# Moving the stick-breaking decode's cross-partition suffix sums to another PSUM bank and revising the row-transpose wait that guards that bank

A Trainium2 kernel in raw Bass, reviewed for correctness before it was run.

## The reference

~~~python
import jax, jax.numpy as jnp
from jax import lax
import numpy as np
D_MODEL = 1024
BATCH = 1
SEQ = 1024
DEPTH = 2
DEC_BATCH = 8
DEC_SEQ = 8
PAST_LEN = 4096
PAGE_SIZE = 128
HEAD_DIM = 64
H_RET = 6
H_SB = 5
H_FOX = 5
D_RET = H_RET * HEAD_DIM
D_SB = H_SB * HEAD_DIM
D_FOX = H_FOX * HEAD_DIM
D_MIX = D_RET + D_SB + D_FOX
IN_WIDTHS = (D_RET, D_RET, D_RET, D_RET, D_SB, D_SB, D_SB, D_SB, D_FOX, D_FOX, D_FOX, D_FOX, H_FOX)
IN_COLS = 4 * D_MIX + H_FOX
PLE_DIM = 256
Q_BLOCK = 128
RET_CHUNK = 128
ROPE_BASE = 10000.0
EPS = 1e-6
kernel_name = "hymba_retention_stickbreak_fox_step"
F32 = jnp.float32
def rms_norm(x, g):
    xf = x.astype(F32)
    y = xf * lax.rsqrt(jnp.mean(xf * xf, axis=-1, keepdims=True) + EPS)
    return (y * g.astype(F32)).astype(x.dtype)
def group_norm_heads(x, g):
    xf = x.astype(F32)
    mu = jnp.mean(xf, axis=-1, keepdims=True)
    var = jnp.mean(jnp.square(xf - mu), axis=-1, keepdims=True)
    y = (xf - mu) * lax.rsqrt(var + EPS)
    return (y * g.astype(F32).reshape(x.shape[2], x.shape[3])).astype(x.dtype)
def heads(a, h):
    return a.reshape(a.shape[0], a.shape[1], h, HEAD_DIM)
def rotary(x, pos):
    half = HEAD_DIM // 2
    inv = ROPE_BASE ** (-jnp.arange(half, dtype=F32) / half)
    ang = pos.astype(F32)[:, None] * inv[None, :]
    cos = jnp.cos(ang)[None, :, None, :]
    sin = jnp.sin(ang)[None, :, None, :]
    xf = x.astype(F32)
    x1, x2 = xf[..., :half], xf[..., half:]
    return jnp.concatenate([x1 * cos - x2 * sin, x1 * sin + x2 * cos], axis=-1).astype(x.dtype)
def to_blocks(a, blk):
    b, t = a.shape[0], a.shape[1]
    return jnp.moveaxis(a.reshape(b, t // blk, blk, *a.shape[2:]), 1, 0)
def from_blocks(a):
    a = jnp.moveaxis(a, 0, 1)
    return a.reshape(a.shape[0], a.shape[1] * a.shape[2], *a.shape[3:])
def retention(q, k, v, s0):
    h = q.shape[2]
    t = q.shape[1]
    blk = min(RET_CHUNK, t)
    log_g = jnp.log1p(-jnp.exp2(-5.0 - jnp.arange(h, dtype=F32)))
    i = jnp.arange(blk, dtype=F32)
    diff = i[:, None] - i[None, :]
    dmask = jnp.where(diff[None] >= 0,
                      jnp.exp(jnp.maximum(diff, 0.0)[None] * log_g[:, None, None]), 0.0)
    q_dec = jnp.exp((i + 1.0)[:, None] * log_g[None, :])
    k_dec = jnp.exp((blk - 1.0 - i)[:, None] * log_g[None, :])
    c_dec = jnp.exp(blk * log_g)
    def step(s, inp):
        qc, kc, vc = inp
        sc = jnp.einsum('bihd,bjhd->bhij', qc, kc) * dmask[None]
        inner = jnp.einsum('bhij,bjhe->bihe', sc, vc)
        cross = jnp.einsum('bihd,bhde->bihe', qc, s) * q_dec[None, :, :, None]
        s_new = s * c_dec[None, :, None, None] + jnp.einsum('bjhd,bjhe->bhde', kc * k_dec[None, :, :, None], vc)
        return s_new, inner + cross
    s_fin, out = lax.scan(step, s0.astype(F32), (to_blocks(q, blk), to_blocks(k, blk), to_blocks(v, blk)))
    return from_blocks(out), s_fin
def stick_breaking(q, k, v, q_pos, k_pos):
    blk = min(Q_BLOCK, q.shape[1])
    scale = HEAD_DIM ** -0.5
    def one(args):
        qb, pb = args
        z = (jnp.einsum('bthd,bshd->bhts', qb, k) * scale).astype(F32)
        mask = k_pos[None, :] < pb[:, None]
        ln1m = jnp.where(mask, jax.nn.log_sigmoid(-z), 0.0)
        rc = lax.cumsum(ln1m, axis=3, reverse=True)
        excl = jnp.concatenate([rc[..., 1:], jnp.zeros_like(rc[..., :1])], axis=-1)
        a = jnp.where(mask, jnp.exp(jax.nn.log_sigmoid(z) + excl), 0.0)
        return jnp.einsum('bhts,bshd->bthd', a.astype(v.dtype), v)
    out = lax.map(one, (to_blocks(q, blk), q_pos.reshape(-1, blk)))
    return from_blocks(out)
def forgetting_attention(q, k, v, q_pos, k_pos, c_q, c_k):
    blk = min(Q_BLOCK, q.shape[1])
    scale = HEAD_DIM ** -0.5
    ck = jnp.transpose(c_k, (0, 2, 1))[:, :, None, :]
    def one(args):
        qb, pb, cb = args
        s = (jnp.einsum('bthd,bshd->bhts', qb, k) * scale).astype(F32)
        s = s + jnp.transpose(cb, (0, 2, 1))[..., None] - ck
        mask = k_pos[None, :] <= pb[:, None]
        p = jax.nn.softmax(jnp.where(mask, s, -jnp.inf), axis=-1)
        return jnp.einsum('bhts,bshd->bthd', p.astype(v.dtype), v)
    out = lax.map(one, (to_blocks(q, blk), q_pos.reshape(-1, blk), to_blocks(c_q, blk)))
    return from_blocks(out)
def mixer(h, q_pos, ret_s0, sb_pk, sb_pv, fox_pk, fox_pv, fox_plogf,
          w_in, b_f, g_ret_gn, g_fox_q, g_fox_k, w_out):
    b, t, _ = h.shape
    proj = h @ w_in
    splits = np.cumsum(IN_WIDTHS)[:-1].tolist()
    (q_r, k_r, v_r, g_r, q_s, k_s, v_s, g_s, q_f, k_f, v_f, g_f, f_logit) = jnp.split(proj, splits, axis=-1)
    qr = rotary(heads(q_r, H_RET), q_pos)
    kr = rotary(heads(k_r, H_RET), q_pos) * (HEAD_DIM ** -0.5)
    o_r, s_new = retention(qr, kr, heads(v_r, H_RET), ret_s0)
    o_r = group_norm_heads(o_r.astype(h.dtype), g_ret_gn).reshape(b, t, D_RET)
    ks_new, vs_new = heads(k_s, H_SB), heads(v_s, H_SB)
    past = sb_pk.shape[1]
    k_pos = jnp.arange(past + t, dtype=jnp.int32)
    ks_all = jnp.concatenate([sb_pk.astype(ks_new.dtype), ks_new], axis=1)
    vs_all = jnp.concatenate([sb_pv.astype(vs_new.dtype), vs_new], axis=1)
    o_s = stick_breaking(heads(q_s, H_SB), ks_all, vs_all, q_pos, k_pos).reshape(b, t, D_SB)
    qf = rms_norm(heads(q_f, H_FOX), g_fox_q)
    kf_new = rms_norm(heads(k_f, H_FOX), g_fox_k)
    vf_new = heads(v_f, H_FOX)
    logf_new = jax.nn.log_sigmoid((f_logit + b_f).astype(F32))
    kf_all = jnp.concatenate([fox_pk.astype(kf_new.dtype), kf_new], axis=1)
    vf_all = jnp.concatenate([fox_pv.astype(vf_new.dtype), vf_new], axis=1)
    logf_all = jnp.concatenate([fox_plogf.astype(F32), logf_new], axis=1)
    c_all = lax.cumsum(logf_all, axis=1)
    o_f = forgetting_attention(qf, kf_all, vf_all, q_pos, k_pos, c_all[:, -t:], c_all).reshape(b, t, D_FOX)
    o = jnp.concatenate([o_r * jax.nn.silu(g_r), o_s * jax.nn.silu(g_s), o_f * jax.nn.silu(g_f)], axis=-1)
    return (o @ w_out, s_new, ks_new, vs_new, kf_new, vf_new, logf_new)
def per_layer_embed(x, p, w_pe, g_pe, w_pg):
    gate = jax.nn.sigmoid((rms_norm(x, g_pe) @ w_pg).astype(F32)).astype(x.dtype)
    return x + (p @ w_pe) * gate
def gather_pages(pool, page_table):
    g = pool[page_table]
    return g.reshape(g.shape[0], g.shape[1] * g.shape[2], *g.shape[3:])
def setup_inputs(seed: int = 0) -> dict:
    key = jax.random.key(seed)
    ks = jax.random.split(key, 24)
    n_pages = PAST_LEN // PAGE_SIZE
    used = DEC_BATCH * n_pages
    n_pool = used + max(1, used // 4)
    perm = jax.random.permutation(ks[0], n_pool)
    page_table = perm[:used].reshape(DEC_BATCH, n_pages).astype(jnp.int32)
    nrm = jax.random.normal
    return {
        "x_prompt": nrm(ks[1], (BATCH, SEQ, D_MODEL), F32),
        "x_sample": nrm(ks[2], (DEC_BATCH, DEC_SEQ, D_MODEL), F32),
        "state_ret": 0.3 * nrm(ks[3], (DEPTH, DEC_BATCH, H_RET, HEAD_DIM, HEAD_DIM), F32),
        "cache_sb_k": nrm(ks[4], (DEPTH, n_pool, PAGE_SIZE, H_SB, HEAD_DIM), F32),
        "cache_sb_v": nrm(ks[5], (DEPTH, n_pool, PAGE_SIZE, H_SB, HEAD_DIM), F32),
        "cache_fox_k": nrm(ks[6], (DEPTH, n_pool, PAGE_SIZE, H_FOX, HEAD_DIM), F32),
        "cache_fox_v": nrm(ks[7], (DEPTH, n_pool, PAGE_SIZE, H_FOX, HEAD_DIM), F32),
        "cache_fox_logf": jax.nn.log_sigmoid(3.0 + nrm(ks[8], (DEPTH, n_pool, PAGE_SIZE, H_FOX), F32)),
        "page_table": page_table,
        "p_prompt": nrm(ks[9], (DEPTH, BATCH, SEQ, PLE_DIM), F32),
        "p_sample": nrm(ks[10], (DEPTH, DEC_BATCH, DEC_SEQ, PLE_DIM), F32),
        "g_norm": 1.0 + 0.05 * nrm(ks[11], (DEPTH, D_MODEL), F32),
        "w_in": nrm(ks[12], (DEPTH, D_MODEL, IN_COLS), F32) * D_MODEL ** -0.5,
        "b_f": jax.random.uniform(ks[13], (DEPTH, H_FOX), F32, 1.0, 5.0),
        "g_ret_gn": 1.0 + 0.05 * nrm(ks[14], (DEPTH, D_RET), F32),
        "g_fox_q": 1.0 + 0.05 * nrm(ks[15], (DEPTH, HEAD_DIM), F32),
        "g_fox_k": 1.0 + 0.05 * nrm(ks[16], (DEPTH, HEAD_DIM), F32),
        "w_out": nrm(ks[17], (DEPTH, D_MIX, D_MODEL), F32) * D_MIX ** -0.5,
        "w_pe": nrm(ks[18], (DEPTH, PLE_DIM, D_MODEL), F32) * PLE_DIM ** -0.5,
        "g_pe": 1.0 + 0.05 * nrm(ks[19], (DEPTH, D_MODEL), F32),
        "w_pg": nrm(ks[20], (DEPTH, D_MODEL, D_MODEL), F32) * D_MODEL ** -0.5,
    }
def reference(x_prompt, x_sample, state_ret, cache_sb_k, cache_sb_v, cache_fox_k, cache_fox_v,
              cache_fox_logf, page_table, p_prompt, p_sample,
              g_norm, w_in, b_f, g_ret_gn, g_fox_q, g_fox_k, w_out, w_pe, g_pe, w_pg):
    bp, tp = x_prompt.shape[0], x_prompt.shape[1]
    ts = x_sample.shape[1]
    past_len = page_table.shape[1] * PAGE_SIZE
    pos_p = jnp.arange(tp, dtype=jnp.int32)
    pos_s = past_len + jnp.arange(ts, dtype=jnp.int32)
    dt = x_prompt.dtype
    zero_ret = jnp.zeros((bp, H_RET, HEAD_DIM, HEAD_DIM), F32)
    empty_sb = jnp.zeros((bp, 0, H_SB, HEAD_DIM), dt)
    empty_fox = jnp.zeros((bp, 0, H_FOX, HEAD_DIM), dt)
    empty_logf = jnp.zeros((bp, 0, H_FOX), F32)
    y_p, y_s = x_prompt, x_sample
    rs_p, rs_s, skp, svp, sks, svs = [], [], [], [], [], []
    fkp, fvp, flp, fks, fvs, fls = [], [], [], [], [], []
    for i in range(DEPTH):
        w = (w_in[i], b_f[i], g_ret_gn[i], g_fox_q[i], g_fox_k[i], w_out[i])
        m, s_new, k1, v1, k2, v2, l2 = mixer(rms_norm(y_p, g_norm[i]), pos_p, zero_ret,
                                             empty_sb, empty_sb, empty_fox, empty_fox, empty_logf, *w)
        y_p = per_layer_embed(y_p + m, p_prompt[i], w_pe[i], g_pe[i], w_pg[i])
        rs_p.append(s_new); skp.append(k1); svp.append(v1); fkp.append(k2); fvp.append(v2); flp.append(l2)
        m, s_new, k1, v1, k2, v2, l2 = mixer(
            rms_norm(y_s, g_norm[i]), pos_s, state_ret[i],
            gather_pages(cache_sb_k[i], page_table), gather_pages(cache_sb_v[i], page_table),
            gather_pages(cache_fox_k[i], page_table), gather_pages(cache_fox_v[i], page_table),
            gather_pages(cache_fox_logf[i], page_table), *w)
        y_s = per_layer_embed(y_s + m, p_sample[i], w_pe[i], g_pe[i], w_pg[i])
        rs_s.append(s_new); sks.append(k1); svs.append(v1); fks.append(k2); fvs.append(v2); fls.append(l2)
    st = lambda lst: jnp.stack(lst, axis=0)
    return (y_p, y_s, st(rs_p), st(rs_s), st(skp), st(svp), st(sks), st(svs),
            st(fkp), st(fvp), st(flp), st(fks), st(fvs), st(fls))
_drawn_inputs = setup_inputs
def setup_inputs(seed=0):
    import zlib
    import numpy as np
    out = dict(_drawn_inputs(seed))
    spreads = {}
    factors = {'cache_fox_logf': 3.857, 'g_ret_gn': 2.69, 'g_fox_q': 8.0, 'g_pe': 4.871}
    for name, (base, spread) in spreads.items():
        noise = np.random.default_rng([zlib.crc32(name.encode()), seed]).standard_normal(out[name].shape)
        drawn = base * np.exp(spread * noise) if base else spread * noise
        out[name] = __import__('jax').numpy.asarray(drawn.astype(out[name].dtype))
    for name, factor in factors.items():
        out[name] = (out[name] * factor).astype(out[name].dtype)
    return out
~~~

## The kernel before

This version failed with a data race:

~~~text
PsumBankConflict: PSUM bank conflict (core 0): DVE READ(ps) and the earlier PE WRITE(ps) both use PSUM bank 4, partitions 0-31, and nothing orders them: the earlier instruction is PE instruction #1989 and engine DVE is only synchronized with PE instructions through #1974. Two engines may not access one 2048-byte PSUM bank within the same 32-partition quadrant at the same time, reads included and whether or not their bytes overlap (here partitions 0-127 on PE and 0-127 on DVE): the bank is one single-ported RAM per partition and the hardware does not arbitrate. On trn2 the NEFF runs to completion and NRT reports TRAINIUM_NC_ERROR_TYPE_PSUM_COLLISION (NRT_EXEC_COMPLETED_WITH_ERR, code 1004), a colliding read can return corrupted data and a colliding Activation or DVE write is mostly dropped; measured for every pairing of a PE write, an Activation read or write and a DVE read or write in one block, clean across quadrants and across banks. Order the two with a semaphore wait, or put them on different banks. (neuron-cc's scheduler fences such pairs, in a pass concourse does not run; Tile serializes the accesses to each PSUM bank.)
Prior Instruction I-5645 :  PE Matmult out=[dt.float32@ps_set+2192:[[4096, 128], [9, 40], [1, 8]]] in=[dt.float32@branch_set+12884:[[15520, 128], [33, 40], [4, 8]], dt.float32@C_set+128:[[2606, 128], [1, 128]]] start_tensor_calc=False stop_tensor_calc=True tile_size=(128, 128) tile_position=(0, 0)  update:S[expo_ready_sb]++1
[cut]
~~~

Parts that the change does not touch are left out, as marked.

~~~python
from contextlib import ExitStack
import numpy as np
import concourse.bass as bass
from concourse import mybir
F32 = mybir.dt.float32
BF16 = mybir.dt.bfloat16
I32 = mybir.dt.int32
ALU = mybir.AluOpType
ACT = mybir.ActivationFunctionType
AX = mybir.AxisListType.X
P = 128
D = 1024
KC = D // P
SEQ = 1024
NT = SEQ // P
SAMPLE = NT
TILES = NT + 1
DEPTH = 2
SEQS, NEW = 8, 8
ROWS = SEQS * NEW
HD = 64
HR, HA = 6, 5
DR, DA = HR * HD, HA * HD
PAGES = 32
PAST = PAGES * P
PLE = 256
EPS = 1e-6
NEG = -1e30
PG8 = 8
GROUPS = PAGES // PG8
QUAD = 4
QUADS = PAGES // QUAD
HI = HA * NEW
SLOT = PAGES + 1
QP = HR // 2
SEG_NAMES = ["rq", "rk", "rv", "rg", "sv", "sg", "sq", "sk", "fg", "fq", "fk", "fv"]
IN_RET = ("sv", "sg")
SEG_COL = dict(rq=0, rk=DR, rv=2 * DR, rg=3 * DR, sq=4 * DR, sk=4 * DR + DA, sv=4 * DR + 2 * DA,
               sg=4 * DR + 3 * DA, fq=4 * DR + 4 * DA, fk=4 * DR + 5 * DA, fv=4 * DR + 6 * DA,
               fg=4 * DR + 7 * DA)
SEG_W = {s: DR if s[0] == "r" else DA for s in SEG_NAMES}
SEG_W["fg"] = DA + HA
ALL_SEGS = SEG_NAMES + ["out0", "out1", "pg0", "pe0", "pg1", "pe1"]
DVE_EVACUATES = {"rq", "rk", "rg", "sg", "fg", "out0", "out1", "pe0", "pe1"}
TURNED = {"rq": TILES, "rk": TILES, "sq": NT, "sk": NT, "fq": NT, "fk": NT}
W_OF = {seg: (0 if seg in ("fq", "fv") else 1 if seg == "fk" else i % 2) for i, seg in enumerate(ALL_SEGS)}
GATE_AT = {"rg": 0, "sg": DR, "fg": DR + DA}
X_LOADS = [(0, 1), (1, 3), (3, 5), (5, NT), (NT, TILES)]
LOAD_OF = [next(i for i, (a, b) in enumerate(X_LOADS) if a <= t < b) for t in range(TILES)]
# ... lines 50 to 64 left out
ATT_FILL = {}
# ... lines 66 to 79 left out
def tables():
# ... lines 81 to 85 left out
    pos[:, :NT] = r[:, None] + P * np.arange(NT)[None, :]
    pos[:, SAMPLE] = PAST + r % NEW
    ang = pos[:, :, None].astype(np.float32) * inv.astype(np.float32)[None, None, :]
    ang = ang.astype(np.float64)
    b, k = r // NEW, r % NEW
    pair_head = 2 * np.arange(QP)[None, :] + (r // HD)[:, None]
    t = {}
    t["ident"] = np.eye(P)
    t["earlier"] = j < i
    t["negones"] = -np.ones((P, P))
    t["ones"] = np.ones((P, P))
    t["neg_upto"] = -1.0 * (j <= i)
    page_of = QUAD * (r % QUADS) + r // 32
    t["later_page"] = (j // QUADS % 4 == i // QUADS % 4) & (page_of[:, None] > page_of[None, :])
    t["neg_upto_new"] = (-1.0 * ((j // NEW == i // NEW) & (j <= i)))[:, :ROWS]
    t["cos"] = np.concatenate([np.cos(ang), np.cos(ang)], -1)
    t["sin"] = np.concatenate([-np.sin(ang), np.sin(ang)], -1)
    t["row_grow"] = np.exp((r[:, None] + 1.0 - P) * log_g)
    t["key_decay"] = np.exp((P - 1.0 - r[:, None]) * log_g) / 8
    t["row_grow_new"] = np.exp((k[:, None] + 1.0 - NEW) * log_g)
    t["key_decay_new"] = np.exp((NEW - 1.0 - k[:, None]) * log_g) / 8
    t["chunk_decay"] = np.exp(P * log_g)[pair_head]
    t["chunk_decay_new"] = np.exp(NEW * log_g)[pair_head]
    t["upto"] = j <= i
    t["upto_new"] = ((j // NEW == i // NEW) & (j <= i))[:, :ROWS]
    t["by_row"] = (r[:, None] % 32 == np.arange(NEW)[None, :])
    t["own_seq"] = b[:, None] == np.arange(SEQS)[None, :]
    t["before"] = i < j
    t["after_neg"] = np.where(i > j, NEG, 0.0)
    q = np.arange(NEW)[None, None, :]
    same = b[:, None, None] == np.arange(SEQS)[None, :, None]
    t["new_neg_sb"] = np.where(same & (k[:, None, None] < q), 0.0, NEG)
    t["new_neg_fox"] = np.where(same & (k[:, None, None] <= q), 0.0, NEG)
    return {n: np.asarray(v, np.float32).reshape(P, -1) for n, v in t.items()}
def table_places():
    at, places = 0, {}
    for name, v in tables().items():
        places[name] = (at, v.shape[1])
        at += v.shape[1]
    return places, at
STORES = 2 + QP + TILES + 2 + TILES
BLOCKS = 5 * GROUPS
SLOTS = 8
BY_ACT = 4
DVE_BLOCKS = (2, 3, 11, 13, 15, 17, 19)
PV_ROUNDS = [[(0, 0), (1, 0), (2, 0), (3, 0)], [(4, 0), (1, 1), (2, 1), (3, 1)], [(0, 1), (4, 1), (2, 2), (3, 2)],
             [(0, 2), (1, 2), (4, 2), (3, 3)], [(0, 3), (1, 3), (2, 3), (4, 3)]]
DECODE_STEPS = {"sb": 5, "fox": 5}
OTHERS = 144
def taken(engine_blocks, b, n):
    if n < 0:
        b, n = b - 1, n + BLOCKS
    return b * len(engine_blocks) + sum(m <= n for m in engine_blocks)
def is_first(b):
    return isinstance(b, int) and b == 0
ACT_BLOCKS = tuple(n for n in range(BLOCKS) if n not in DVE_BLOCKS)
class Steps:
    def __init__(self, eng, sem):
        self.eng, self.sem, self.n, self.base = eng, sem, 0, 0
    def __call__(self, ins):
        self.n += 1
        ins.then_inc(self.sem, 1)
        self.eng.wait_ge(self.sem, self.base + self.n)
    def turn(self, b, per, first):
        self.base, self.n = b * per + first, 0
def step_program(nc, x_prompt, x_sample, state_ret, cache_sb_k, cache_sb_v, cache_fox_k,
                 cache_fox_v, cache_fox_logf, page_table, p_prompt, p_sample, g_norm, w_in, b_f,
                 g_ret_gn, g_fox_q, g_fox_k, w_out, w_pe, g_pe, w_pg, consts,
                 y_prompt, y_sample, rs_prompt, rs_sample, sbk_prompt, sbv_prompt, sbk_sample,
                 sbv_sample, foxk_prompt, foxv_prompt, foxl_prompt, foxk_sample, foxv_sample,
                 foxl_sample):
    n_pool = cache_sb_k.shape[1]
    residual_dram = nc.dram_tensor("residual_scratch", (TILES * P, D), F32, kind="Internal").ap()
    decoded_dram = nc.dram_tensor("decoded_scratch", (2, ROWS, DA), F32, kind="Internal").ap()
    places, n_consts = table_places()
    with ExitStack() as ctx:
        def sb(name, shape, dt=F32):
            return ctx.enter_context(nc.sbuf_tensor(name, shape, dt))
        def sem(name):
            return ctx.enter_context(nc.semaphore(name))
        xT = sb("xT", [P, KC, SEQ + ROWS])
        O = sb("O", [P, TILES, D])
        W = [sb(f"W{i}", [P, KC, 512]) for i in range(2)]
        C = sb("C", [P, n_consts])
        reset = sb("reset", [P, HI * SLOT], BF16)
        pages = sb("pages", [1, SEQS * PAGES], I32)
        page_rows = sb("page_rows", [P, 2], I32)
        gT = sb("gT", [P, 2, KC])
        g_ret_b = sb("g_ret_b", [P, DR])
        g_fq_b = sb("g_fq_b", [P, HD])
        g_fk_b = sb("g_fk_b", [P, HD])
        b_f_b = sb("b_f_b", [P, HA])
        eps = sb("eps", [P, 1])
        small = sb("small", [P, 256])
        row_max = sb("row_max", [P, P])
        q_new = sb("q_new", [ROWS, DA + HD])
        k_new = sb("k_new", [ROWS, DA])
# ... lines 183 to 201 left out
        TR = SEQ + ROWS
# ... lines 203 to 243 left out
        NZ = HI * SLOT
# ... lines 245 to 263 left out
        ps = ctx.enter_context(nc.psum_tensor("ps", [P, 8, 512], F32))
# ... lines 265 to 336 left out
        for k in ("sb", "fox"):
            dec[k] = {n: sem(f"{n}_{k}") for n in (
# ... lines 339 to 341 left out
                "v_used", "pv_done", "last_summed", "o_emptied", "loaded", "den_ready")
                      if n not in other_kind[k]}
        page_ready = sem("page_ready")
        page_carry = sem("page_carry")
# ... lines 346 to 361 left out
        PROJ_R, RET, PROJ_S, ATT_S, DEC_S, PROJ_F, ATT_F, DEC_F = range(8)
        PROJ_SEGS = {PROJ_R: SEG_NAMES[0:4], PROJ_S: SEG_NAMES[6:8], PROJ_F: SEG_NAMES[9:12]}
        OUT_SEGS, GATED_SEGS = ["out0", "out1"], ["pg0", "pe0", "pg1", "pe1"]
        KIND = {ATT_S: "sb", ATT_F: "fox", DEC_S: "sb", DEC_F: "fox"}
        CACHE = {"sb": (cache_sb_k, cache_sb_v), "fox": (cache_fox_k, cache_fox_v)}
        INNER_BANKS = (2, 6)
        OWN_BANK = 5
        UNITS = [(t, NT - 1 - t, h) for t in reversed(range(NT)) for h in range(HA)]
# ... lines 370 to 393 left out
        def _(sp):
# ... lines 395 to 416 left out
            def load_k(L, kind, b, g, pages_of_group=PG8):
                cache = CACHE[kind][0]
                s = dec[kind]
                if not (isinstance(b, int) and 4 * b + g < 2):
                    sp.wait_ge(s["kt_ready"], b * 20 + 5 * (g - 1))
                for p, pg in enumerate(page_numbers(mybir.EngineType.SP, b * PAGES + g * PG8, pages_of_group)):
# ... lines 423 to 628 left out
        def _(pe):
# ... lines 630 to 640 left out
            def turn_mixed(t):
                R = rows(t)
# ... lines 643 to 653 left out
            def segment_start(seg, t, L):
                i = ALL_SEGS.index(seg)
                n = i * TILES + t
                if t == 0 and seg == "rq":
                    pe.wait_ge(first_w, 32 * (L + 1))
                elif t == 0:
                    pe.wait_ge(w_loaded[W_OF[seg]], 16 * loads_of(seg))
                if seg == "out0":
# ... lines 662 to 668 left out
            def segment_steps(seg, t, first, end):
                R = rows(t)
# ... lines 671 to 724 left out
            def retention(L):
                def at(h):
                    return h // 2, slice((h % 2) * HD, (h % 2) * HD + HD)
                def scores(t):
                    R = rows(t)
# ... lines 730 to 743 left out
                def inner(t):
                    R = rows(t)
# ... lines 746 to 751 left out
                    for pr in range(QP):
                        outs = [ps[0:R, INNER_BANKS[a], pr * HD:(pr + 1) * HD] for a in range(2)]
                        for a in range(2):
                            h = 2 * pr + a
                            m = masked_new[0:R, h, :] if t == SAMPLE else masked[:, t % 2, h, :]
                            ins = pe.matmul(outs[a], m, v_r[0:R, t, h * HD:(h + 1) * HD],
                                            start=True, stop=not with_state)
                        for a in range(2 if with_state else 0):
                            q = at(a)[1]
# ... lines 761 to 790 left out
            def attention(phase, L):
# ... lines 792 to 815 left out
                def weigh(u):
# ... lines 817 to 819 left out
                    if c == 0 and kind == "sb" and i >= 1:
                        pe.wait_ge(att_copied[kind], i)
                    elif c == 0 and kind == "fox" and i >= 2:
                        pe.wait_ge(att_done[kind], i - 1)
                    heads = [(a, 2 * c + a) for a in range(2) if 2 * c + a < HA]
# ... lines 825 to 865 left out
            def decode(phase, L):
# ... lines 867 to 872 left out
                    w = min(P, DA - c * P)
                    ins = pe.transpose(ps[0:w, 7, c * ROWS:(c + 1) * ROWS], k_new[:, c * P:c * P + w],
                                       ident[0:ROWS, 0:ROWS])
                ins.then_inc(s["new_turned"], 1)
                def new_scores():
                    pe.wait_ge(s["new_ready"], 1)
                    for c in range(3):
                        ins = pe.matmul(ps[0:ROWS, 4, c * P:(c + 1) * P], kT_new[:, c, :], qd[:, :, c, :],
                                        start=True, stop=True)
                    ins.then_inc(s["new_scored"], 1)
                    if kind == "fox":
                        for half in range(2):
                            pe.wait_ge(page_ready, half + 1)
                            pe.matmul(ps[:, 6 + half, 0:HA], const("later_page"), page_sum[:, half, :, 0],
                                      start=True, stop=True).then_inc(page_carry, 1)
                def turn_blocks(b, blocks):
                    for n in blocks:
                        g, kk = n // 5, n % 5
                        if kk == 0:
                            pe.wait_ge(s[f"k{g % 2}"], PG8 * 16 * (b * 2 + g // 2 + 1))
                        if not is_first(b) or n >= 2:
                            by_act = (n - 2) % BLOCKS in ACT_BLOCKS
                            pe.wait_ge(s["kt_act" if by_act else "kt_dve"],
                                       taken(ACT_BLOCKS if by_act else DVE_BLOCKS, b, n - 2))
                        for m in range(4):
                            at = (5 * m + kk) * P
                            ins = pe.transpose(ps[:, n % 2, m * P:(m + 1) * P], ringK[g % 2][:, at:at + P],
                                               ident)
                        ins.then_inc(s["kt_ready"], 1)
                def score(b, g):
                    n = 5 * g + 4
                    pe.wait_ge(s["kt_act"], taken(ACT_BLOCKS, b, n))
                    if not is_first(b) or any(m <= n for m in DVE_BLOCKS):
                        pe.wait_ge(s["kt_dve"], taken(DVE_BLOCKS, b, n))
                    if g == 0:
                        pe.wait_ge(s["q_ready"], b + 1)
                    if not is_first(b) or g >= 2:
                        pe.wait_ge(s["rows_out"], 5 * b + g - (1 if g >= 2 else 0) if g else 5 * b)
                    for kk in range(5):
                        bank = 3 if kk == 4 else (5 if g % 2 else 2)
                        q = 32 * (g if kk == 4 else kk)
                        ins = pe.matmul(ps[q:q + 32, bank, :], q_now[:, kk, :], kT_d[(5 * g + kk) % SLOTS],
                                        start=True, stop=True, tile_position=(0, q), skip_group_check=True)
                    ins.then_inc(s["scores_done"], 1)
                def turn_rows(b, j):
                    pe.wait_ge(s["rows_out"], 5 * b + j + 1)
                    if j >= 2:
                        pe.wait_ge(s["z_drained"], 5 * b + j - 1)
                    elif not is_first(b) and kind == "fox":
                        pe.wait_ge(s["soft_ready"], b)
                    for m in range(4):
                        ins = pe.transpose(ps[:, 6 + j % 2, m * P:(m + 1) * P],
                                           z_rows[:, 2 if j == 4 else j % 2, m * P:(m + 1) * P], ident)
                    ins.then_inc(s["z_turned"], 1)
                def fold_first(b):
                    if kind == "fox":
                        pe.wait_ge(s["soft_in"], b + 1)
                        pe.transpose(ps[:, 6, 0:P], row_max[:], ident).then_inc(s["fold_ready"], 1)
                def fold(b):
                    if kind == "sb":
                        pe.wait_ge(s["sum_ready"], b + 1)
                        quads = later.rearrange("p (r s) -> p r s", s=SLOT)[:, :, 0:SLOT:QUAD]
                        out = ps[:, 4, OTHERS:OTHERS + HI * (QUADS + 1)].rearrange("p (r q) -> p r q", r=HI)
                        pe.matmul(out, const("before"), quads, start=True, stop=False, skip_group_check=True)
                        pe.matmul(out[:, :, 0:QUADS], const("earlier"), quads[:, :, 1:], start=False, stop=True,
                                  skip_group_check=True).then_inc(s["expo_ready"], 1)
                    else:
                        pe.wait_ge(s["fold_out"], b + 1)
                        pe.matmul(ps[:, 6, P:P + HI], ones[0:HI, :], small[0:HI, 120:120 + HI], start=True,
                                  stop=True).then_inc(s["bias_ready"], 1)
                def weigh(b, g):
                    pr = probs.rearrange("p (h i s) -> p h i s", h=HA, i=NEW)
                    def out(h, a):
                        return ps[32 * a:32 * a + NEW, 4, (h // 4) * HD:(h // 4 + 1) * HD]
                    if g == 0:
                        pe.wait_ge(s["probs_ready"], b + 1)
                        pe.wait_ge(s["o_emptied"], b + 1)
                    if isinstance(b, int) and b == SEQS - 1 and g >= 2:
                        values = ringK[g % 2]
                        pe.wait_ge(s[f"v_last{g % 2}"], PG8 * 16)
                    else:
                        values = ringV[:, g % 2]
                        pe.wait_ge(v_in[kind][g % 2], PG8 * 16 * (b * 2 + g // 2 + 1 + L * (SEQS * 2 - 1)))
                    for first in range(0, PG8, 4):
                        for four in PV_ROUNDS:
                            for a, (h, p) in enumerate(four):
                                c = (first + p) * DA + h * HD
                                ins = pe.matmul(out(h, a), pr[:, h, :, g * PG8 + first + p], values[:, c:c + HD],
                                                start=False, stop=False, tile_position=(0, 32 * a),
                                                skip_group_check=True)
                    ins.then_inc(s["v_used"], 1)
                    if g < GROUPS - 1:
                        return
                    for h in range(HA):
                        ins = pe.matmul(out(h, h % 4), pr[0:ROWS, h, :, PAGES], v_new[:, h * HD:(h + 1) * HD],
                                        start=False, stop=True, tile_position=(0, 32 * (h % 4)),
                                        skip_group_check=True)
                    if kind == "fox":
                        pe.wait_ge(s["den_ready"], b + 1)
                        for h, a in [(0, 0), (1, 1), (2, 2), (3, 3), (4, 0), (4, 1), (4, 2), (4, 3)]:
                            q = 32 * a
                            ins = pe.matmul(ps[q:q + NEW, 4, P + h // 4:P + h // 4 + 1],
                                            small[:, 40 + h * NEW:40 + (h + 1) * NEW], ones[:, 0:1],
                                            start=True, stop=True, tile_position=(0, q),
                                            skip_group_check=True)
                    ins.then_inc(s["pv_done"], 1)
                def sequence(b, before=None, two_before=None):
                    turn_blocks(b, range(0, 5))
                    if before is not None:
                        fold_first(before)
                    else:
                        new_scores()
                    turn_blocks(b, range(5, 8))
                    if two_before is not None:
                        weigh(two_before, 3)
                    score(b, 0)
                    turn_blocks(b, range(8, 10))
                    if before is not None:
                        fold(before)
                    turn_blocks(b, range(10, 13))
                    turn_rows(b, 0)
                    score(b, 1)
                    turn_blocks(b, range(13, 15))
                    if before is not None:
                        weigh(before, 0)
                    turn_rows(b, 1)
                    turn_blocks(b, range(15, 18))
                    score(b, 2)
                    turn_blocks(b, range(18, 20))
                    if before is not None:
                        weigh(before, 1)
                    turn_rows(b, 2)
                    score(b, 3)
                    turn_rows(b, 3)
                    turn_rows(b, 4)
                    if before is not None:
                        weigh(before, 2)
                sequence(0)
# ... lines 1011 to 1022 left out
            with pe.Fori(0, DEPTH) as L:
# ... lines 1024 to 1039 left out
                for t in range(TILES):
                    R = rows(t)
# ... lines 1042 to 1054 left out
        def _(act):
# ... lines 1056 to 1069 left out
            def turned_to(seg, t):
# ... lines 1071 to 1073 left out
                if seg[0] == "f":
                    dst = qT_f if seg == "fq" else kT_f
                    ins = act.activation(
                        dst[0:HD + 1, :, t * P:(t + 1) * P],
                        bank2(bank, HA * P)[0:HD + 1].rearrange("p (h n) -> p h n", h=HA), ACT.Copy)
                elif seg[0] == "r":
                    dst = qT_r if seg == "rq" else kT_r
                    ins = act.activation(
# ... lines 1082 to 1096 left out
            def value_tile(seg, t):
                R = rows(t)
# ... lines 1099 to 1104 left out
            def project(segs, L):
                for seg in segs:
# ... lines 1107 to 1112 left out
                    for t in range(TILES):
# ... lines 1114 to 1120 left out
                        if seg in GATE_AT:
                            gate_tile(seg, t)
                        elif seg in ("rv", "fv"):
                            value_tile(seg, t)
                        elif seg in ("sq", "sk"):
                            act.wait_ge(proj_ready, n + 1)
                            m = turn_index(seg, t)
# ... lines 1128 to 1140 left out
                            ins.then_inc(emptied_act, 1)
                        elif seg in ("fq", "fk"):
                            act.wait_ge(proj_ready, n + 1)
                            m = turn_index(seg, t)
                            if not (seg == "fq" and t < 2) and t < SAMPLE:
                                act.wait_ge(turned, m - 1)
                            if t == SAMPLE:
# ... lines 1148 to 1159 left out
                            act.activation(small[0:R, 10:15], small[0:R, 5:10], ACT.Sqrt, bias=eps[0:R],
                                           scale=1.0 / HD).then_inc(head_roots, 1)
                        elif seg[:2] == "pg":
                            act.wait_ge(proj_ready, n + 1)
                            if seg == "pg1":
# ... lines 1165 to 1172 left out
            def retention():
                def norm_heads(t):
                    R = rows(t)
# ... lines 1176 to 1243 left out
            def decode(phase, L):
# ... lines 1245 to 1253 left out
                def take_blocks(b, blocks):
                    for n in blocks:
                        act.wait_ge(s["kt_ready"], b * BLOCKS + n + 1)
                        if n >= SLOTS:
                            act.wait_ge(s["scores_done"], b * GROUPS + (n - SLOTS) // 5 + 1)
                        elif not is_first(b):
                            act.wait_ge(s["scores_done"], b * GROUPS + (n - SLOTS + BLOCKS) // 5 + 1 - GROUPS)
                        act.activation(kT_d[n % SLOTS], ps[:, n % 2, :], ACT.Copy).then_inc(s["kt_act"], 1)
                def take_rows(b, j):
                    act.wait_ge(s["scores_done"], b * GROUPS + min(j, 3) + 1)
                    if not is_first(b) or 2 <= j < 4:
                        act.wait_ge(s["z_turned"], 5 * b + (j - 1 if 2 <= j < 4 else (j - 1 if j < 2 else 0)))
                    act.activation(z_rows[:, 2 if j == 4 else j % 2, :],
# ... lines 1267 to 1278 left out
                def sequence(b, before=None):
                    take_blocks(b, (0, 1))
                    if before is not None:
                        soften(before)
                    take_blocks(b, (4,))
                    if is_first(b):
                        bring_keys(2)
                    take_blocks(b, (5, 6, 7))
                    take_rows(b, 0)
                    take_blocks(b, (8, 9))
                    if is_first(b):
                        bring_keys(3)
                    take_blocks(b, (10, 12))
                    if before is not None:
                        exponentiate(before)
                    take_rows(b, 1)
# ... lines 1295 to 1307 left out
            with act.Fori(0, DEPTH) as L:
# ... lines 1309 to 1321 left out
                for t in range(TILES):
                    R = rows(t)
# ... lines 1324 to 1327 left out
                for t in range(TILES):
                    R = rows(t)
# ... lines 1330 to 1337 left out
        def _(dve):
# ... lines 1339 to 1370 left out
            def project(segs):
                for seg in segs:
# ... lines 1373 to 1376 left out
                    for t in range(TILES):
# ... lines 1378 to 1382 left out
                        if seg in ("rq", "rk"):
# ... lines 1384 to 1386 left out
                            for src, a, z in pieces(seg, t):
# ... lines 1388 to 1394 left out
                                for c in range(2):
# ... lines 1396 to 1399 left out
                                    ins.then_inc(*((emptied_dve, 1) if last else (steps_sem, 1)))
                                    link.n += not last
                            dve.wait_ge(steps_sem, link.base + link.n)
                            dve.wait_ge(emptied_dve, evac_count(seg, t))
# ... lines 1404 to 1414 left out
                            dve.wait_ge(nat_ready, nat_count(seg, t))
                        elif seg in GATE_AT:
                            gate_tile(seg, t)
                        elif seg in ("fq", "fk"):
                            m = turn_index(seg, t)
                            dve.wait_ge(emptied_act, evac_count(seg, t))
# ... lines 1421 to 1440 left out
                            dve.wait_ge(nat_ready, nat_count(seg, t))
                        elif seg[:3] == "out":
                            if seg == "out0" and t == 4:
                                gate_decoded("fox").then_inc(sample_mixed, 1)
# ... lines 1445 to 1456 left out
                            if c == 1 and t >= 2:
                                normed(1, t - 2)
                        elif seg[:2] == "pe":
                            c = int(seg[-1])
                            dve.wait_ge(proj_ready, n + 1)
# ... lines 1462 to 1479 left out
            def retention():
# ... lines 1481 to 1486 left out
                def mask(t):
                    R, new = rows(t), t == SAMPLE
                    dve.wait_ge(scores_r, t + 1)
                    if t >= 2 and not new:
                        dve.wait_ge(inner_r, t - 1)
                    upto = const("upto_new" if new else "upto")[0:R, 0:R].unsqueeze(1).broadcast_to([R, QP, R])
# ... lines 1493 to 1536 left out
                def square_sums(t):
                    R = rows(t)
                    dve.wait_ge(squares_r, t + 1)
                    dve.tensor_reduce(small[0:R, 30:36], ret_sq[0:R], AX, ALU.add).then_inc(sums_r, 1)
                def mix(t):
                    R = rows(t)
# ... lines 1543 to 1675 left out
            def decode(phase, L):
# ... lines 1677 to 1691 left out
                def prepare():
# ... lines 1693 to 1705 left out
                    for c in range(3):
                        to = new_rows[:, :, 2 * NEW * c:min(HI, 2 * NEW * (c + 1))]
                        link(dve.tensor_tensor(to, to, new_z[:, :, c, 0:to.shape[2]], ALU.add))
                    link(dve.memset(ps[:, 4, 0:P], 0.0))
# ... lines 1710 to 1713 left out
                def queries(b, first=False):
                    if not first:
                        dve.wait_ge(s["scores_done"], b * GROUPS)
                    dve.tensor_copy(q_now[:, :, 0:2 * NEW], qd[:, b]).then_inc(s["q_ready"], 1)
                def take_blocks(b, blocks):
                    for n in blocks:
                        dve.wait_ge(s["kt_ready"], b * BLOCKS + n + 1)
                        if n >= SLOTS:
                            dve.wait_ge(s["scores_done"], b * GROUPS + (n - SLOTS) // 5 + 1)
                        elif not is_first(b):
                            dve.wait_ge(s["scores_done"], b * GROUPS + (n - SLOTS + BLOCKS) // 5 + 1 - GROUPS)
                        dve.tensor_copy(kT_d[n % SLOTS], ps[:, n % 2, :]).then_inc(s["kt_dve"], 1)
                def drain(b, j):
                    dve.wait_ge(s["z_turned"], 5 * b + j + 1)
                    if j == 0 and not is_first(b):
                        dve.wait_ge(s["probs_ready"], b)
                    by_pair = zr[:, :, 0:PAGES].rearrange("p r (g m two) -> p g r m two", g=GROUPS, two=2)
                    src = ps[:, 6 + j % 2, :].rearrange("p (m k r) -> p k r m", m=4, k=4)
                    if j == 4:
                        for g in range(GROUPS):
                            ins = dve.tensor_copy(by_pair[:, g, 3 * NEW:, :, 1], src[:, g, 0:2 * NEW])
                    else:
                        for kk in range(2):
                            dve.tensor_copy(by_pair[:, j, 2 * NEW * kk:2 * NEW * (kk + 1), :, 0],
                                            src[:, kk, 0:2 * NEW])
                        dve.tensor_copy(by_pair[:, j, 4 * NEW:, :, 0], src[:, 2, 0:NEW])
                        dve.tensor_copy(by_pair[:, j, 0:NEW, :, 1], src[:, 2, NEW:2 * NEW])
                        ins = dve.tensor_copy(by_pair[:, j, NEW:3 * NEW, :, 1], src[:, 3, 0:2 * NEW])
                    ins.then_inc(s["z_drained"], 1)
                def soften_first(b):
                    link(dve.tensor_copy(zr[0:ROWS, :, PAGES], new_rows[:, b]))
                    dve.wait_ge(s["z_drained"], 5 * b + 5)
                    if kind == "sb":
                        dve.scalar_tensor_tensor(soft, zs, -1.0, zs, ALU.mult, ALU.min).then_inc(s["soft_in"], 1)
                    else:
                        fb = forget[:, :, bass.ds(b * PAGES, PAGES)].unsqueeze(2).broadcast_to(
                            [P, HA, NEW, PAGES])
                        link(dve.tensor_tensor(z4[:, :, :, 0:PAGES], z4[:, :, :, 0:PAGES], fb, ALU.add))
                        dve.tensor_reduce(row_max[:, 0:HI], zr, AX, ALU.max).then_inc(s["soft_in"], 1)
                def soften(b):
                    if kind == "sb":
                        dve.wait_ge(s["soft_act"], 2 * b + 2)
                        link(dve.scalar_tensor_tensor(soft, zs, 0.0, soft, ALU.max, ALU.add))
                        dve.tensor_tensor_scan(later[:, ::-1], reset[:, ::-1], soft[:, ::-1], 0.0, ALU.mult,
                                               ALU.add).then_inc(s["sum_ready"], 1)
                        dve.wait_ge(s["sum_ready"], b + 1)
                        link(dve.tensor_tensor(zs, zs, later, ALU.subtract))
                    else:
                        dve.wait_ge(s["fold_ready"], b + 1)
                        link(dve.tensor_reduce(small[0:HI, 180:181], ps[0:HI, 6, 0:P], AX, ALU.max, negate=True))
                        dve.tensor_scalar(small[0:HI, 120:120 + HI], ident[0:HI, 0:HI], small[0:HI, 180:181], None,
                                          ALU.mult).then_inc(s["fold_out"], 1)
                def exponents(b):
                    if kind == "sb":
                        dve.wait_ge(s["expo_ready"], b + 1)
                        others = ps[:, 4, OTHERS:OTHERS + HI * (QUADS + 1)].rearrange("p (r q) -> p r q", r=HI)
                        zq = zr[:, :, 0:PAGES].rearrange("p r (q k) -> p r q k", k=QUAD)
                        link(dve.tensor_tensor(zq, zq, bc(others[:, :, 0:QUADS], [P, HI, QUADS, QUAD]), ALU.subtract))
                        dve.tensor_tensor(zr[:, :, PAGES], zr[:, :, PAGES], others[:, :, QUADS], ALU.subtract)\
                            .then_inc(s["soft_ready"], 1)
                    else:
                        dve.wait_ge(s["bias_ready"], b + 1)
                        dve.tensor_tensor(zr, zr, bc(ps[:, 6, P:P + HI], [P, HI, SLOT]), ALU.add)\
                            .then_inc(s["soft_ready"], 1)
                def denominators(b):
                    if kind == "fox":
                        dve.wait_ge(s["probs_ready"], b + 1)
                        dve.tensor_reduce(small[:, 40:40 + HI], probs.rearrange("p (r s) -> p r s", s=SLOT), AX,
                                          ALU.add).then_inc(s["den_ready"], 1)
                def take(b):
                    dve.wait_ge(s["pv_done"], b + 1)
                    o = ps[:, 4, 0:P].rearrange("p (a d) -> p a d", a=2)
                    if kind == "sb":
                        link(dve.tensor_copy(decoded[:, b], o))
                    else:
                        link(dve.reciprocal(small[:, 182:184], ps[:, 4, P:P + 2]))
                        link(dve.tensor_tensor(decoded[:, b], o, bc(small[:, 182:184], [P, 2, HD]), ALU.mult))
                    dve.memset(ps[:, 4, 0:P], 0.0).then_inc(s["o_emptied"], 1)
                def sequence(b, before=None, two_before=None):
                    queries(b, before is None)
                    take_blocks(b, (2, 3))
                    if before is None:
                        prepare()
                    else:
                        soften(before)
                    if two_before is not None:
                        take(two_before)
                    if before is not None:
                        exponents(before)
                    take_blocks(b, (11,))
                    drain(b, 0)
                    if before is not None:
                        denominators(before)
                    take_blocks(b, (13,))
                    drain(b, 1)
                    take_blocks(b, (15, 17, 19))
                    drain(b, 2)
                    drain(b, 3)
                    drain(b, 4)
                    soften_first(b)
                sequence(0)
                sequence(1, 0)
                first = link.n - 2 * DECODE_STEPS[kind]
                with dve.Fori(2, SEQS) as b:
# ... lines 1818 to 1857 left out
_INS = ["x_prompt", "x_sample", "state_ret", "cache_sb_k", "cache_sb_v", "cache_fox_k", "cache_fox_v",
        "cache_fox_logf", "page_table", "p_prompt", "p_sample", "g_norm", "w_in", "b_f", "g_ret_gn",
        "g_fox_q", "g_fox_k", "w_out", "w_pe", "g_pe", "w_pg"]
_OUTS = [(1, SEQ, D), (SEQS, NEW, D), (DEPTH, 1, HR, HD, HD), (DEPTH, SEQS, HR, HD, HD),
# ... lines 1862 to 1865 left out
def kernel(**inputs):
# ... lines 1867 to 1871 left out
    for name in _INS:
        a = np.ascontiguousarray(inputs[name])
        arrays[f"in_{name}_dram"] = a
        args.append(nc.dram_tensor(f"in_{name}_dram", a.shape, _mybir.dt.from_np(a.dtype),
# ... lines 1876 to 1878 left out
    args.append(nc.dram_tensor("in_consts_dram", consts.shape, F32, kind="ExternalInput").ap())
    for i, shape in enumerate(_OUTS):
        args.append(nc.dram_tensor(f"out_{i}_dram", shape, F32, kind="ExternalOutput").ap())
# ... lines 1882 to 1885 left out
~~~

## The change

The stick-breaking decode sums the softplus terms of later positions across partitions with two matmuls in `fold`, and `exponents` subtracts the result on DVE. The change takes that 360-column result out of bank 4, where the probability-times-value output of an earlier sequence is still being read, and puts it in bank 6. Bank 6 is also the target of the even `turn_rows` steps, so `turn_rows(b, 0)` now waits for `soft_ready` in both decode kinds. The wait for `j == 1` is dropped because PE has already passed the same wait at `j == 0`.

~~~diff
--- before.py
+++ after.py
@@ -130,9 +130,8 @@
 DVE_BLOCKS = (2, 3, 11, 13, 15, 17, 19)
 PV_ROUNDS = [[(0, 0), (1, 0), (2, 0), (3, 0)], [(4, 0), (1, 1), (2, 1), (3, 1)], [(0, 1), (4, 1), (2, 2), (3, 2)],
              [(0, 2), (1, 2), (4, 2), (3, 3)], [(0, 3), (1, 3), (2, 3), (4, 3)]]
 DECODE_STEPS = {"sb": 5, "fox": 5}
-OTHERS = 144
 def taken(engine_blocks, b, n):
     if n < 0:
         b, n = b - 1, n + BLOCKS
     return b * len(engine_blocks) + sum(m <= n for m in engine_blocks)
@@ -917,9 +916,9 @@
                 def turn_rows(b, j):
                     pe.wait_ge(s["rows_out"], 5 * b + j + 1)
                     if j >= 2:
                         pe.wait_ge(s["z_drained"], 5 * b + j - 1)
-                    elif not is_first(b) and kind == "fox":
+                    elif j == 0 and not is_first(b):
                         pe.wait_ge(s["soft_ready"], b)
                     for m in range(4):
                         ins = pe.transpose(ps[:, 6 + j % 2, m * P:(m + 1) * P],
                                            z_rows[:, 2 if j == 4 else j % 2, m * P:(m + 1) * P], ident)
@@ -931,9 +930,9 @@
                 def fold(b):
                     if kind == "sb":
                         pe.wait_ge(s["sum_ready"], b + 1)
                         quads = later.rearrange("p (r s) -> p r s", s=SLOT)[:, :, 0:SLOT:QUAD]
-                        out = ps[:, 4, OTHERS:OTHERS + HI * (QUADS + 1)].rearrange("p (r q) -> p r q", r=HI)
+                        out = ps[:, 6, 0:HI * (QUADS + 1)].rearrange("p (r q) -> p r q", r=HI)
                         pe.matmul(out, const("before"), quads, start=True, stop=False, skip_group_check=True)
                         pe.matmul(out[:, :, 0:QUADS], const("earlier"), quads[:, :, 1:], start=False, stop=True,
                                   skip_group_check=True).then_inc(s["expo_ready"], 1)
                     else:
@@ -1765,9 +1764,9 @@
                                           ALU.mult).then_inc(s["fold_out"], 1)
                 def exponents(b):
                     if kind == "sb":
                         dve.wait_ge(s["expo_ready"], b + 1)
-                        others = ps[:, 4, OTHERS:OTHERS + HI * (QUADS + 1)].rearrange("p (r q) -> p r q", r=HI)
+                        others = ps[:, 6, 0:HI * (QUADS + 1)].rearrange("p (r q) -> p r q", r=HI)
                         zq = zr[:, :, 0:PAGES].rearrange("p r (q k) -> p r q k", k=QUAD)
                         link(dve.tensor_tensor(zq, zq, bc(others[:, :, 0:QUADS], [P, HI, QUADS, QUAD]), ALU.subtract))
                         dve.tensor_tensor(zr[:, :, PAGES], zr[:, :, PAGES], others[:, :, QUADS], ALU.subtract)\
                             .then_inc(s["soft_ready"], 1)
~~~

## The check

The check is the build for the chip, then a run in the instruction-level simulator with its race detector on. The run must end, and the outputs must be finite and agree with the reference within bounds. The ways it can end:

A. it passes
B. a data race: two accesses to the same memory (SBUF, PSUM or DRAM) that nothing orders, a PSUM bank conflict among them
C. a semaphore race: a wait that different increments can meet, or an increment or clear that is not ordered with a wait and can change what the wait sees
D. deadlock or hang: instructions wait on each other for ever, whether the build finds the cycle, the simulator stops, or the run times out
E. NaN or inf turns up in an output or on the way
F. wrong values: finite, but they differ from the reference by more than the check allows
G. a read of memory that was never written or still holds another tile's data, or an access out of bounds
H. the build refuses the kernel: no space, an operand or instruction that the hardware rules do not allow, or a check of the builder such as low-precision accumulation
I. the chip stops the program with an error

## The review, before the run

**The reported conflict.** In `sequence(b, b-1, b-2)` PE runs `weigh(b-2, 3)` and then `fold(b-1)`. DVE runs `soften(b-1)`, `take(b-2)` and then `exponents(b-1)`. `take(b-2)` is ordered only after `pv_done`, so a `fold` into bank 4 could overlap its read and its memset. With `fold` in bank 6, the next PE write to bank 4 is `weigh(b-1, 0)`. That waits for `o_emptied >= b`, which the memset in `take(b-2)` supplies on top of the initial count. Fox already uses bank 4 this way.

**Bank 6, older reads against the new write.** The last reader before `fold(b-1)` is `drain(b-1, 4)`, since `6 + 4 % 2 = 6`. `soften_first(b-1)` waits `z_drained >= 5(b-1)+5`. The scan in `soften(b-1)` comes later on DVE and increments `sum_ready`. `fold` waits `sum_ready >= (b-1)+1`, so all earlier drains are complete. The same edge protects bank 7 for `turn_rows(b, 1)` against `drain(b-1, 3)`.

**Bank 6, new write against its reader.** `exponents` waits `expo_ready >= b`, which the second matmul increments, and PE matmuls complete in order.

**Bank 6, reader against the next write.** After `fold(b-1)` PE issues blocks 10 to 12 into banks 0 and 1, then `turn_rows(b, 0)`. That waits `soft_ready >= b`. The last `tensor_tensor` of `exponents(b-1)` makes it exactly b, and the first is finished through `link`. Dropping `j == 1` loses nothing, because PE is in order.

**After the last sequence.** `weigh(7, 0)` waits `probs_ready >= 8`, and those probabilities are computed from the scores that `exponents(7)` finishes. Later phases therefore cannot reach bank 6 while that read is running.

**Deadlock from the new wait.** For `soft_ready = b`, DVE needs blocks 2 and 3, `soft_act`, `pv_done` for b-2 and `expo_ready` for b-1. The PE sources all precede `turn_rows(b, 0)`. Block 12 needs block 10 taken by ACT. ACT takes it after `take_rows(b, 0)`, which needs `scores_done >= 4b+1` and `z_turned >= 5b-1`, both already met. ACT reaches `exponentiate(before)` only after blocks 10 and 12. In `sequence(1, 0)` there is no `take`, and `soft_ready >= 1` comes from `exponents(0)`. No cycle appears.

**Semaphore use.** `soft_ready` has one incrementing engine and one increment per sequence. PE's last sb wait is for 7 in the loop, and it precedes the drains that lead to count 8. A clear placed after a wait for 8 is ordered behind PE's wait.

**Written bits.** As the Trainium skill's PSUM page says, a start matmul clears a whole bank's bits per quadrant, and an accumulation without start over zeroed data is correct either way. `fold` no longer clears bank 4, but `weigh` uses `start=False` over columns 0:128, which `memset(ps[:, 4, 0:P], 0.0)` zeroes. In bank 6 the first `fold` matmul starts all 360 columns. The second adds to 8 of every 9, and no transpose comes between them.

**Shape and values.** `HI * (QUADS + 1) = 40 * 9 = 360`, which fits 512 columns, and the view is identical on both engines. `before` over `quads` plus `earlier` over `quads[:, :, 1:]`, with the own-partition `later` subtracted in `soften`, gives the full suffix sum when one quad holds four consecutive positions per partition. The operands are unchanged. `DECODE_STEPS["sb"]` remains 5 linked steps: two in `soften` and one each in `exponents`, `take` and `soften_first`.

**Group check.** Every ninth `fold` column never receives `stop=True`, and `turn_rows` transposes follow in that bank without `skip_group_check`. Bank 4 already has this pattern: head 4's sb outputs in quadrants 1 to 3 are never stopped, and fox `new_scores` follows there without the flag.

**Least trusted place.** Bank 6 around `fold`, `exponents` and `turn_rows(b, 0)` deserves the least trust. The ordering there closes. The remaining risk is code after the old stopping point, including the fox decode and the second layer, which the previous run did not reach.

A 0.80, B 0.06, C 0.02, D 0.03, E 0.02, F 0.05, G 0.01, H 0.01, I 0.00

Forecast: A.

## The result

The version failed with a data race.

~~~text
PsumBankConflict: PSUM bank conflict (core 0): PE WRITE(ps) and the earlier DVE READ(ps) both use PSUM bank 6, partitions 0-31, and nothing orders them: the earlier instruction is DVE instruction #993 and engine PE is only synchronized with DVE instructions through #991. Two engines may not access one 2048-byte PSUM bank within the same 32-partition quadrant at the same time, reads included and whether or not their bytes overlap (here partitions 0-127 on DVE and 0-127 on PE): the bank is one single-ported RAM per partition and the hardware does not arbitrate. On trn2 the NEFF runs to completion and NRT reports TRAINIUM_NC_ERROR_TYPE_PSUM_COLLISION (NRT_EXEC_COMPLETED_WITH_ERR, code 1004), a colliding read can return corrupted data and a colliding Activation or DVE write is mostly dropped; measured for every pairing of a PE write, an Activation read or write and a DVE read or write in one block, clean across quadrants and across banks. Order the two with a semaphore wait, or put them on different banks. (neuron-cc's scheduler fences such pairs, in a pass concourse does not run; Tile serializes the accesses to each PSUM bank.)
Prior Instruction I-12612 : DVE TensorTensor wait:S[steps_sem]>=409 out=[dt.float32@branch_set+12800:[[15520, 128], [1, 640]]] in=[dt.float32@branch_set+12800:[[15520, 128], [1, 640]], dt.float32@ps_set+3072:[[4096, 128], [1, 5], [0, 128]]] op=AluOpType.add  update:S[forget_part]++1
Current Instruction I-7250 :  PE Matmult wait:S[rows_out_fox]>=1 out=[dt.float32@ps_set+3072:[[4096, 128], [1, 128]]] in=[dt.float32@C_set:[[2606, 128], [1, 128]], dt.float32@work_set:[[5504, 128], [1, 128]]] start_tensor_calc=True stop_tensor_calc=True is_transpose=True tile_size=(128, 128) tile_position=(0, 0) 
~~~

## The repair

A later version passed the same check. Against the failing version:

~~~diff
--- before.py
+++ after.py
@@ -983,18 +983,20 @@
                         new_scores()
                     turn_blocks(b, range(5, 8))
                     if two_before is not None:
                         weigh(two_before, 3)
                     score(b, 0)
                     turn_blocks(b, range(8, 10))
                     if before is not None:
                         fold(before)
                     turn_blocks(b, range(10, 13))
+                    if before is None and kind == "fox":
+                        pe.wait_ge(forget_part, 2)
                     turn_rows(b, 0)
                     score(b, 1)
                     turn_blocks(b, range(13, 15))
                     if before is not None:
                         weigh(before, 0)
                     turn_rows(b, 1)
                     turn_blocks(b, range(15, 18))
                     score(b, 2)
                     turn_blocks(b, range(18, 20))
~~~

## Why

**What collided.** The earlier access is a DVE add that reads `ps_set+3072`. A bank holds 512 fp32 columns, so 3072 is column 0 of bank 6. The pattern `[1, 5], [0, 128]` reads `HA` = 5 columns, each broadcast 128 times, and the add increments `forget_part`.

Those five columns come from `new_scores` in the fox decode: `pe.matmul(ps[:, 6 + half, 0:HA], const("later_page"), ...)` with `half` 0, followed by `.then_inc(page_carry, 1)`.

The later access is a PE transpose into the same bank, carrying `wait:S[rows_out_fox]>=1`. `turn_rows` waits for `5 * b + j + 1`, so the value 1 means b = 0 and j = 0. It is the first transpose of `turn_rows(0, 0)` in `sequence(0)`.

**Why nothing orders them.** In code order PE runs `new_scores`, `turn_blocks(b, range(5, 8))`, `score(b, 0)`, `turn_blocks` over 8 to 12, and then `turn_rows(b, 0)`.

- In `new_scores` PE waits `page_ready` up to 2. The wait for 1 comes before the bank 6 matmul, so it cannot cover the read. The wait for 2 comes after that matmul; the code behind its increment is left out, and the report shows that it does not cover the read.
- `score(0, 0)` waits `kt_dve >= taken(DVE_BLOCKS, 0, 4)`, which is 2. That covers blocks 2 and 3, which DVE takes before `prepare()`. Its wait `q_ready >= 1` is met by `queries`, which DVE runs earlier still.
- Blocks 8 to 12 wait on the takes of blocks 6 to 10. All of those are ACT blocks.
- `turn_rows(0, 0)` waits only for `rows_out`. The `soft_ready` branch is skipped because `is_first(0)` holds.

None of these waits, as far as the code is printed, depends on the add. The tool confirms that none does: the add is DVE #993 and PE is synchronized through #991. The next higher DVE count PE asks for is at block 13, `kt_dve >= 3`, which comes after `turn_rows(0, 0)`.

**Relation to the change.** The gap is older than the change. For b = 0 the old `elif not is_first(b) and kind == "fox"` and the new `elif j == 0 and not is_first(b)` both skip the wait, and fox never used `OTHERS`. Moving the sb `fold` to bank 6 removed the earlier bank 4 report, and the run then got as far as the fox decode.

**The repair.** `pe.wait_ge(forget_part, 2)` before `turn_rows(b, 0)` is placed on the first fox sequence only (`before is None and kind == "fox"`). It makes PE wait for the increment attached to the add itself. This is a real ordering, and it does not merely silence the checker.

The value 2 fits one increment per half, for banks 6 and 7. Only the bank 6 increment is printed. The repaired run ended, so the count does reach 2.

The wait cannot close a cycle through `page_carry`, because PE has already issued both of those matmuls in `new_scores`. Later sequences do not need it: they do not run `new_scores`, and they wait `soft_ready >= b`.

The repair leaves the bank move and the `soft_ready` edit untouched, and the version passed with them in place.

**Not settled.** The DVE line holding the add is left out, and instruction #991 cannot be identified from the printed lines. Which layer's trip the report came from is not shown. Whether bank 7 needed the wait as well is also open: `kt_dve >= 3` precedes `turn_rows(0, 1)` and may already cover it.

## On a chip

It would do harm on a chip if the two accesses overlap. The Trainium skill's PSUM page says a PE write and a DVE read of one bank and quadrant are not arbitrated: the run ends with status 1004 and the read mostly returns wrong data. By the code, the transpose also writes columns 0:128 over the five page carries, so even a late, non-overlapping read would add scores in their place.

## The review in hindsight

The review closed bank 6 for the sb path and for trips with a predecessor, and that part held: the repaired version passes with those lines unchanged. It went wrong in treating that as the whole bank: "Bank 6 around `fold`, `exponents` and `turn_rows(b, 0)` deserves the least trust. The ordering there closes." It traced `fold`, `exponents`, the drains and the transposes in that bank, and did not trace the fox setup write in `new_scores` or its reader.

`new_scores` is printed in full and writes `ps[:, 6 + half, 0:HA]` for fox. The review mentions fox `new_scores` only for bank 4. The increment of `page_carry` suggests that some engine consumes the result, and GpSimd and DMA cannot read PSUM, so the reader must be ACT or DVE.

Tracing `sequence(0)` from there to `turn_rows(0, 0)` gives `kt_dve >= 2`, `q_ready >= 1`, ACT counts, the key-load waits and `rows_out`, with the `soft_ready` branch skipped by `is_first(b)`. No PE wait in that stretch is shown to depend on the read of the page carries. The reader's line is left out, so its engine could not be confirmed by reading, but the missing edge could be suspected.

The review did name the fox decode as unreached code, yet gave B only 0.06.

## What to carry to other kernels

When a PSUM bank is moved or its guard edited, list every writer and reader of that bank in all modes and phases, including one-time setup results, and find the edge from each reader to the next writer. Trace the first trip separately, because a wait skipped by a first-trip test can leave the setup reads unguarded. A race report stops the run, so clearing it says nothing about later code, where an older gap may be waiting.
